# A change to a kernel

A Trainium2 kernel in raw Bass. Each change is traced through the code before it is run; then its result is given, and at the end why.

## The inputs

From the reference program:

~~~python
D_MODEL = 1024
BATCH = 1
SEQ = 512
DEPTH = 2
DEC_BATCH = 8
DEC_SEQ = 4
PAST_LEN = 4096
PAGE_SIZE = 128
HG_HEADS = 4
HG_DK = 128
HG_DV = 128
GLA_HEADS = 4
GLA_DK = 64
GLA_DV = 128
GLA_RANK = 16
GLA_GATE_NORM = 16.0
ML_HEADS = 4
ML_DK = 128
ML_DV = 128
N_BRANCH = 3
BRANCH_W = 512
D_FF = 2816
CHUNK = 64
EPS = 1e-6
NEG_BIG = -1e30
_SPLIT_SIZES = (
    HG_HEADS * HG_DK, HG_HEADS * HG_DK, HG_HEADS * HG_DV, HG_HEADS * HG_DV,
    GLA_HEADS * GLA_DK, GLA_HEADS * GLA_DK, GLA_HEADS * GLA_DV, GLA_HEADS * GLA_DV,
    GLA_RANK,
    ML_HEADS * ML_DK, ML_HEADS * ML_DK, ML_HEADS * ML_DV, ML_HEADS * ML_DV,
    ML_HEADS, ML_HEADS,
    N_BRANCH * D_MODEL,
)
D_IN = int(sum(_SPLIT_SIZES))
_SPLIT_IDX = [int(v) for v in np.cumsum(_SPLIT_SIZES)[:-1]]
kernel_name = "hybrid_hgrn2_gla_mlstm_macaron_step"
_drawn_inputs = setup_inputs
def setup_inputs(seed: int = 0) -> dict:
    key = jax.random.key(seed)
    ks = jax.random.split(key, 32)
    nrm = lambda k, shape, scale: jax.random.normal(k, shape, jnp.float32) * scale
    gain = lambda k, shape: 1.0 + nrm(k, shape, 0.02)
    hd = (DEPTH, DEC_BATCH)
    return {
        "x_prompt": nrm(ks[0], (BATCH, SEQ, D_MODEL), 1.0),
        "x_sample": nrm(ks[1], (DEC_BATCH, DEC_SEQ, D_MODEL), 1.0),
        "state_hgrn": nrm(ks[2], hd + (HG_HEADS, HG_DK, HG_DV), 0.5),
        "state_gla": nrm(ks[3], hd + (GLA_HEADS, GLA_DK, GLA_DV), 1.0),
        "state_mlstm_C": nrm(ks[4], hd + (ML_HEADS, ML_DK, ML_DV), 0.5),
        "state_mlstm_n": nrm(ks[5], hd + (ML_HEADS, ML_DK), 0.5),
        "state_mlstm_m": nrm(ks[6], hd + (ML_HEADS,), 1.0),
        "ffn1_norm": gain(ks[7], (DEPTH, D_MODEL)),
        "ffn1_w_up": nrm(ks[8], (DEPTH, D_MODEL, 2 * D_FF), D_MODEL ** -0.5),
        "ffn1_w_down": nrm(ks[9], (DEPTH, D_FF, D_MODEL), D_FF ** -0.5),
        "mix_norm": gain(ks[10], (DEPTH, D_MODEL)),
        "w_in": nrm(ks[11], (DEPTH, D_MODEL, D_IN), D_MODEL ** -0.5),
        "hgrn_lb_raw": nrm(ks[12], (DEPTH, HG_HEADS * HG_DK), 0.1),
        "hgrn_out_norm": gain(ks[13], (DEPTH, HG_DV)),
        "gla_w_gate_lr": nrm(ks[14], (DEPTH, GLA_RANK, GLA_HEADS * GLA_DK), GLA_RANK ** -0.5),
        "gla_b_gate": nrm(ks[15], (DEPTH, GLA_HEADS * GLA_DK), 0.1),
        "gla_out_norm": gain(ks[16], (DEPTH, GLA_DV)),
        "mlstm_b_i": nrm(ks[17], (DEPTH, ML_HEADS), 0.1),
        "mlstm_b_f": jnp.linspace(3.0, 6.0, ML_HEADS, dtype=jnp.float32)[None, :] + nrm(ks[18], (DEPTH, ML_HEADS), 0.1),
        "mlstm_out_norm": gain(ks[19], (DEPTH, ML_DV)),
        "w_branch": nrm(ks[20], (DEPTH, N_BRANCH, BRANCH_W, D_MODEL), BRANCH_W ** -0.5),
        "w_out": nrm(ks[21], (DEPTH, D_MODEL, D_MODEL), D_MODEL ** -0.5),
        "ffn2_norm": gain(ks[22], (DEPTH, D_MODEL)),
        "ffn2_w_up": nrm(ks[23], (DEPTH, D_MODEL, 2 * D_FF), D_MODEL ** -0.5),
        "ffn2_w_down": nrm(ks[24], (DEPTH, D_FF, D_MODEL), D_FF ** -0.5),
        "final_norm": gain(ks[25], (D_MODEL,)),
    }
def setup_inputs(seed=0):
    import zlib
    import numpy as np
    out = dict(_drawn_inputs(seed))
    spreads = {}
    factors = {'ffn1_norm': 2.777,
     'hgrn_out_norm': 17.89,
     'gla_out_norm': 20.216,
     'mlstm_out_norm': 23.489,
     'ffn2_norm': 5.245,
     'final_norm': 7.84}
    for name, (base, spread) in spreads.items():
        noise = np.random.default_rng([zlib.crc32(name.encode()), seed]).standard_normal(out[name].shape)
        drawn = base * np.exp(spread * noise) if base else spread * noise
        out[name] = jnp.asarray(drawn.astype(out[name].dtype))
    for name, factor in factors.items():
        out[name] = (out[name] * factor).astype(out[name].dtype)
    return out
~~~

## The kernel

This version passes the check below. Parts that the changes do not touch are left out, as marked.

~~~python
import itertools
import numpy as np
from contextlib import ExitStack
import concourse.bass as bass
from concourse import mybir
F32, F32R, U8 = mybir.dt.float32, mybir.dt.float32r, mybir.dt.uint8
ALU = mybir.AluOpType
ACT = mybir.ActivationFunctionType
P = 128
D_MODEL, D_FF, DEPTH = 1024, 2816, 2
SEQ, DEC_B, DEC_T = 512, 8, 4
SMP = DEC_B * DEC_T
TOK = SEQ + SMP
HALF = TOK // 2
KT = D_MODEL // P
HEADS, CH = 4, 128
# ... lines 17 to 23 left out
FF_BLOCK = 8
# ... lines 25 to 27 left out
HALF_FAST, FAST = FF_TILES // 2 - 1, FF_TILES - 2
# ... lines 29 to 51 left out
PIECES = FFN2_D0 + FFN_PIECES
TILE_BASE = [EXTRA + l * TILES for l in range(DEPTH)]
PIECE_BASE = [EXTRA + l * STREAM for l in range(DEPTH)]
# ... lines 55 to 61 left out
PG = {"next ffn1": 0, "mix": 8, "ffn2": 16}
P_HN, P_BG, P_BI, P_BF, P_LR = 24, 27, 29, 30, 31
NPAR = P_LR + 256
C_ID, C_DIAG, C_NEG = 0, 128, 256
C_NEGS = C_NEG + 128
C_SEL = C_NEGS + 32
C_BM = C_SEL + 512
NCONST = C_BM + 8
# ... lines 70 to 80 left out
def weave(tiles, steps, keep=2):
# ... lines 82 to 133 left out
DRAM_AT = {p: dram_of(x) for p, x in zip(PIECE_AT, TILE_LIST)}
# ... lines 135 to 155 left out
class Chain:
    def __init__(self, eng, sem):
        self.eng, self.sem, self.base, self.n = eng, sem, ONE, 0
    def did(self, ins):
        ins.then_inc(self.sem, 1)
        self.n += 1
    def sync(self):
        self.eng.wait_ge(self.sem, self.base + self.n)
    def link(self, ins):
        self.did(ins)
        self.sync()
def build(nc, wst, xT, par_d, lb_d, const_d, lvm_d, fg_d, st_h, st_g, st_c, st_n, st_m,
          yT, p_h, p_g, p_c, p_n, s_h, s_g, s_c, s_n, s_m, x_keep):
    ctx = ExitStack()
    with ctx:
        top = [(nc.sbuf_base + 31) // 32 * 32]
        def sb(name, shape, dt=F32, at=None):
            size = 1 if dt == U8 else 4
            for d in shape[1:]:
                size *= d
            if at is None:
                at = top[0]
                top[0] += (size + 31) // 32 * 32
            return nc.alloc_sbuf_tensor_at(name, shape, dt, offset=at), at
        X, X_at = sb("X", [P, KT, TOK])
        Hh, _ = sb("Hh", [P, KT, TOK], F32R)
        Hl, _ = sb("Hl", [P, KT, TOK], F32R)
# ... lines 183 to 196 stand in the diff
        tmp, tmp_at = sb("tmp", [P, 6, TOK])
        vblk, _ = sb("vblk", [2 * SMP, 512], at=tmp_at + 3 * TOK * 4)
        qm, _ = sb("qm", [P, DEC_B * (SMP + DEC_T)], at=tmp_at + 4 * TOK * 4)
        nPb, _ = sb("nPb", [P, HEADS, NCH - 1, SMP], at=tmp_at + 5 * TOK * 4)
        qnS, _ = sb("qnS", [P, HEADS, SMP], at=tmp_at + 5 * TOK * 4 + HEADS * (NCH - 1) * SMP * 4)
        osb, _ = sb("osb", [P, P], at=tmp_at + 4 * TOK * 4 + DEC_B * (SMP + DEC_T) * 4)
# ... lines 203 to 208 stand in the diff
        nst, nst_at = sb("nst", [SMP + HEADS, P])
        nS, _ = sb("nS", [P, SMP])
        nP, _ = sb("nP", [P, HEADS, NCH])
        nO, _ = sb("nO", [P, SMP + HEADS])
        nOt, _ = sb("nOt", [SMP + HEADS, P], at=nst_at)
        m0, _ = sb("m0", [HEADS, DEC_B])
        mO, _ = sb("mO", [HEADS, 1 + DEC_B])
        mch, _ = sb("mch", [HEADS, 1 + NCH])
# ... lines 217 to 220 left out
        att, att_at = sb("att", [P, 4, TOK])
        gates, gates_at = sb("gates", [P, KT, TOK])
        vts, vts_at = sb("vts", [2 * SMP, 4, P])
# ... lines 224 to 229 stand in the diff
        Ah, f1 = sb("Ah", [P, FF_BLOCK, TOK], F32R, arena)
        Al, f2 = sb("Al", [P, FF_BLOCK, TOK], F32R, arena + FF_BLOCK * TOK * 4)
        Mh, _ = sb("Mh", [P, KT, TOK], F32R, b_at)
        Ml, _ = sb("Ml", [P, KT, TOK], F32R, b_at + KT * TOK * 4)
        pair, _ = sb("pair", [P, 4, 512], at=vts_at)
        Sh, _ = sb("Sh", [P, 7, 512], F32R, kbuf_at)
        Sl, _ = sb("Sl", [P, 7, 512], F32R, kbuf_at + 7 * 512 * 4)
        wsum, _ = sb("wsum", [P, 3, 512], at=kbuf_at + 14 * 512 * 4)
        assert gates_at + KT * TOK * 4 == kbuf_at + 17 * 512 * 4
        hx_at = X_at + KT * TOK * 4
        gained, _ = sb("gained", [P, KT, TOK], at=hx_at)
# ... lines 241 to 243 left out
        tx, _ = sb("tx", [P, 2, FF_BLOCK, TOK], at=f1)
# ... lines 245 to 249 left out
        KB = [kbuf[:, :, :], R1[1][:, 2:4, :], R1[2]]
# ... lines 251 to 254 left out
        dps = [ctx.enter_context(nc.psum_tensor(f"dense{i}", [P, 2, 512], F32)) for i in range(2)]
        SA = ctx.enter_context(nc.psum_tensor("SA", [P, 2, 512], F32))
        SB = ctx.enter_context(nc.psum_tensor("SB", [P, 2, 512], F32))
        def sem(name):
            return ctx.enter_context(nc.semaphore(name))
# ... lines 260 to 265 left out
        consts_in = sem("consts_in")
# ... lines 267 to 283 left out
        norm_h, norm_hi, norm_lo = sem("norm_h"), sem("norm_hi"), sem("norm_lo")
        pre_hi, pre_lo, hq_mul = sem("pre_hi"), sem("pre_lo"), sem("hq_mul")
        ffn_hi, ffn_lo = sem("ffn_hi"), sem("ffn_lo")
# ... lines 287 to 293 stand in the diff
        dve_began = sem("dve_began")
        row_x = sem("row_x")
        row_y = sem("row_y")
# ... lines 297 to 312 left out
        stack = const[:, C_DIAG:C_DIAG + SMP]
        own = const[0:2 * SMP, C_DIAG + SMP:C_DIAG + SMP + 4]
# ... lines 315 to 318 left out
        def f32(ap):
            return ap.bitcast(F32)
# ... lines 321 to 327 left out
        def hidden_at(i, a, b):
            at = a + 2 - b * FF_BLOCK
# ... lines 330 to 334 left out
        def _(sp):
# ... lines 336 to 349 left out
            def load_seven(f, i):
# ... lines 351 to 356 left out
                at, n = gate_piece(f, i), (f - 1) * FAST + i
# ... lines 358 to 361 left out
                sp.dma_start(slot(A11), wst[at, :, 0:512]).then_inc(a11_in, 16)
# ... lines 363 to 365 left out
                sp.dma_start(slot(A12), wst[at, :, 512:1024]).then_inc(a12_in, 16)
# ... lines 367 to 369 left out
                sp.dma_start(slot(A22), wst[at + 1, :, 512:1024]).then_inc(a22_in, 16)
# ... lines 371 to 396 left out
            for L in range(DEPTH):
# ... lines 398 to 401 left out
                for p in range(MIX_PIECES):
                    at, source = PIECE_BASE[L] + (MIX_P0 + p), L * PIECES + (MIX_D0 + DRAM_AT[p])
# ... lines 404 to 407 left out
                    if p in SINGLE:
                        half = slice(SINGLE[p] * 512, SINGLE[p] * 512 + 512)
                        sp.wait_ge(raw_free, at + 1)
# ... lines 411 to 418 left out
        def _(pool):
            pool.sem_inc(w_used, RING - 1)
            pool.sem_inc(q_lo_pool, ONE)
            def split(p, pair, j, cols, parts=(0, 1)):
# ... lines 423 to 425 left out
                for q in range(2):
# ... lines 427 to 433 left out
                    pool.tensor_tensor(Wl[:, j, cs], raw[:, j, cs], f32(Wh[:, j, cs]), ALU.subtract).then_inc(glink, 1)
# ... lines 435 to 439 left out
            def chunk(f, c):
                i0, i1 = FAST_AT[c], FAST_AT[c + 1]
                at, n0, n1 = gate_piece(f, i0), (f - 1) * FAST + i0, (f - 1) * FAST + i1
# ... lines 443 to 488 left out
            def half_ffn(p0):
                c = 0
                for b, nf in enumerate((FF_BLOCK, FF_BLOCK, FF_LAST)):
# ... lines 492 to 494 left out
                    for i in range(1 if b == 0 else 0, nf // 2):
# ... lines 496 to 498 left out
                        for q, src in ((S3, pair[:, 2, :]), (S4, wsum[:, 2, :]), (A22, pair[:, 3, :])):
                            pool.wait_ge(q_hi, (HALF_AT[b] + i) * 7 + (q + 1))
                            pool.tensor_tensor(Sl[:, q, :], src, f32(Sh[:, q, :]), ALU.subtract).then_inc(q_lo_pool, 1)
# ... lines 502 to 530 left out
        def _(pe):
            def dense(p, t, ring, slot, use, hi, lo, k0, nk, first=None, part=None, opens=None, last=1, ks=None,
# ... lines 533 to 535 left out
                for k in ks or (range(nk) if part is None else range(part * nk // 2, (part + 1) * nk // 2)):
# ... lines 537 to 541 left out
                    for n, (w, x) in enumerate(((Wh, hi), (Wh, lo), (Wl, hi))):
                        for a in range(2):
                            mm = pe.matmul(dps[slot][:, a, 0:HALF], w[:, ring, w0:w0 + 128],
# ... lines 545 to 549 left out
                if part != 0 and (ks is None or ks[-1] == nk - 1):
                    mm.then_inc(tile_done, last)
            def rms(n):
                last = n == 3 * DEPTH
                pe.wait_ge(ssq_ready, n + 1)
                for a in range(2):
                    mm = pe.matmul(SB[:, a, 0:HALF], ones[:, :], tmp[:, 3, a * HALF:(a + 1) * HALF],
                                   start=True, stop=not last)
                if last:
                    pe.wait_ge(sq_in, n * KT + KT)
                    for a in range(2):
                        mm = pe.matmul(SB[:, a, 0:HALF], ones[:, :], tmp[:, 5, a * HALF:(a + 1) * HALF],
                                       start=False, stop=True)
                mm.then_inc(rms_sum, 1)
            def ffn(L, t0, p0, norm_no, which):
# ... lines 565 to 570 left out
                def fast(i):
# ... lines 572 to 575 left out
                    for q, out, opens, copied, read, x in (
# ... lines 577 to 594 left out
                        for k in range(4):
                            for m, (w, xs) in enumerate(((Sh, x[0]), (Sh, x[1]), (Sl, x[0]))):
                                mm = pe.matmul(out, w[:, q, k * 128:(k + 1) * 128], xs[:, k, :],
                                               start=(opens and k == 0 and m == 0), stop=(k == 3 and m == 2),
                                               skip_group_check=True)
                        mm.then_inc(prod_done, 1)
# ... lines 601 to 633 left out
            def sample_products(br):
                for hh in range(HEADS):
                    mm = pe.matmul(SB[0:SMP, 0, hh * SMP:(hh + 1) * SMP], KB[br][:, kt(br, hh), SEQ:TOK],
                                   R0[br][:, hh, SEQ:TOK], start=True, stop=True)
                return mm
            def state_query(L, br, h, out):
                n = st_no(br, h)
                pe.wait_ge(st_in[n % 2], L * 80 + 16 * (n // 2 + 1))
                pe.sem_inc(step_began, 1)
# ... lines 643 to 653 left out
            def step(L, s):
# ... lines 655 to 658 left out
                pe.sem_inc(step_began, 1)
                mm = None
                Q, K, V = R0[br], KB[br], R2[br]
# ... lines 662 to 667 stand in the diff
                            mm = pe.matmul(bank[:, a, 0:HALF], par[0:16, P_LR + i * 128:P_LR + (i + 1) * 128],
                                           glr[:, a * HALF:(a + 1) * HALF], start=True, stop=True)
                elif kind == "cols":
                    pe.wait_ge(row_x, L + 1)
                    pe.wait_ge(row_e, L + 1)
                    pe.sem_inc(step_began, 1)
# ... lines 674 to 679 left out
                    pe.sem_inc(step_began, 1)
                    mm = tpose(SB[:, 0, 0:SMP], nst[0:SMP, :], ident[0:SMP, 0:SMP])
                elif kind == "v":
                    for i in range(2):
                        for c in range(NCH):
                            tpose(SA[:, i, c * CH:(c + 1) * CH], V[:, 2 * h + i, c * CH:(c + 1) * CH], ident)
                        mm = both(SB[0:2 * SMP, 0, i * P:(i + 1) * P], V[:, 2 * h + i, SEQ:TOK], ident)
                elif kind == "d":
                    for i in range(2):
                        hh = 2 * h + i
                        for c in range(NCH):
                            cs = slice(c * CH, (c + 1) * CH)
                            mm = pe.matmul(SA[:, i, cs], K[:, kt(br, hh), cs], Q[:, hh, cs], start=True, stop=True)
                    if h == 0:
                        mm = sample_products(br)
                elif kind == "lv":
                    bs, hf = 1 << h, 1 << (h - 1)
                    for hh in range(0, HEADS, 2 if br == 1 else 1):
                        for c in range(NCH):
                            col = (hh % 2) * 256 + c * 64
                            if br == 1:
                                qs = Q[:, hh:hh + 2, c * CH:(c + 1) * CH].rearrange("p h (n b) -> p h n b", b=bs)
                                o = SA[:, hh // 2, :].rearrange("p (h n) -> p h n", h=2)
                                for s0 in range(0, CH, bs) if hf >= 32 else (0,):
                                    e, n = (s0 + hf, 1) if hf >= 32 else (CH, CH // bs)
                                    o0 = c * 64 + s0 // bs * hf
                                    mm = pe.matmul(o[s0:e, :, o0:o0 + n * hf].rearrange("p h (n b) -> p h n b", b=hf),
# ... lines 707 to 709 left out
                            if hf >= 32:
                                for s0 in range(0, CH, bs):
                                    o0 = col + s0 // bs * hf
                                    mm = pe.matmul(SA[s0:s0 + hf, hh // 2, o0:o0 + hf],
# ... lines 714 to 717 left out
                            q = Q[:, hh, c * CH:(c + 1) * CH].rearrange("p (n b) -> p n b", b=bs)[:, :, hf:bs]
                            mm = pe.matmul(SA[:, hh // 2, col:col + 64], K[:, kt(br, hh), c * CH:(c + 1) * CH],
                                           q, start=True, stop=True)
                    if h <= S_LEVELS:
                        mm = sample_products(br)
                elif kind == "a":
                    for c in range(NCH):
# ... lines 725 to 735 stand in the diff
                        if h == 0:
                            for c in range(NCH):
                                mm = tpose((SA, SB)[i // 2][:, i % 2, c * CH:(c + 1) * CH],
# ... lines 739 to 741 left out
                    if h == 1:
                        mm = state_query(L, br, 0, SA[:, 1, 0:P])
                elif kind == "u":
                    for hh in range(HEADS):
                        for c in range(NCH):
                            cs = slice(c * CH, (c + 1) * CH)
                            if br == 1:
                                e = 64 * (hh % 2)
                                mm = pe.matmul(SA[e:e + 64, hh // 2, cs], Tk[:, hh // 2, c * CH + e:c * CH + e + 64],
                                               V[:, hh, cs], start=True, stop=True)
                            else:
                                mm = pe.matmul((SA, SB)[hh // 2][:, hh % 2, cs], Tk[:, hh, cs], V[:, hh, cs],
                                               start=True, stop=True)
                elif kind == "un":
                    for hh in range(HEADS):
                        for c in range(NCH):
# ... lines 758 to 764 stand in the diff
                    heads = [(hh, slice(hh * SMP, (hh + 1) * SMP)) for hh in range(HEADS)]
                    for hh, g in heads:
                        pe.matmul(SA[g, 0, :], ones[:, 0:SMP], att[:, hh, 0:SEQ], start=True, stop=False,
                                  skip_group_check=True)
                    for c in range(1, NCH):
                        for hh, g in heads:
                            cs = slice(c * CH, (c + 1) * CH)
                            pe.matmul(SA[g, 0, cs], nPb[:, hh, c - 1, :], Q[:, hh, cs], start=False, stop=True,
                                      skip_group_check=True)
                    for hh, g in heads:
                        pe.matmul(SA[g, 1, 0:SMP], ones[:, 0:SMP], qnS[:, hh, :], start=True, stop=False,
                                  skip_group_check=True)
                    for hh, g in heads:
# ... lines 778 to 786 stand in the diff
                        cs = slice(c * CH, (c + 1) * CH)
                        pe.matmul(SA[:, 0, cs], V[:, h, cs], att[:, h, cs], start=True, stop=(c == 0))
                        if c:
                            ps = slice((c - 1) * CH, c * CH)
                            pe.matmul(SA[:, 0, cs], K[:, kt(br, h), ps], Q[:, h, cs], start=False, stop=True)
                    mm = pe.matmul(SA[:, 1, 0:SMP], osb[:, :], stack, start=True, stop=True)
                elif kind == "z":
# ... lines 794 to 801 left out
                    for a in range(2):
                        mm = pe.matmul(SA[:, a, 0:HALF], ones[:, :], tmp[:, 2, a * HALF:(a + 1) * HALF],
                                       start=True, stop=True)
                    if h < HEADS - 1:
# ... lines 806 to 812 stand in the diff
            for L in range(DEPTH):
                ffn(L, FFN1_T0[L], FFN1_T0[L], L * 3, 0)
                for s in ORDER:
# ... lines 816 to 837 left out
        def _(act):
# ... lines 839 to 843 left out
            def act_norm(n):
# ... lines 845 to 849 left out
                act.activation(tmp[:, 2, :], tmp[:, 2, :], ACT.Exp, scale=-0.5).then_inc(rs_ready, 1)
            def mix_norm(L):
                def hi(k):
                    act.wait_ge(norm_h, L * KT + (k + 1))
                    act.activation(Hh[:, k, :], tmp[:, k % 2, :], ACT.Copy).then_inc(norm_hi, 1)
# ... lines 855 to 863 left out
            def high(f, i, q):
# ... lines 865 to 868 left out
                act.activation(Sh[:, q, :], slot(q), ACT.Copy).then_inc(q_hi, 1)
# ... lines 870 to 872 left out
            def ffn(L, t0, norm_no, which):
# ... lines 874 to 876 left out
                def products(i, a, b, ahead=True):
# ... lines 878 to 882 left out
                    act.activation(tmp[:, 3, 0:HALF], SA[:, 0, 0:HALF], ACT.Copy).then_inc(prod_copy, 1)
# ... lines 884 to 888 left out
                    act.activation(tmp[:, j, HALF:TOK], SB[:, 0, 0:HALF], ACT.Copy).then_inc(prod_copy, 1)
# ... lines 890 to 898 left out
                    act.activation(Ah[:, hidden_at(i, a, b), :], tmp[:, j:j + 1, :], ACT.Copy).then_inc(ffn_hi, 1)
# ... lines 900 to 903 left out
                def combined_hi(g):
                    act.wait_ge(t_sum, f * 8 + 4 * g + 4)
                    act.activation(Th[which][:, 2 * g:2 * g + 2, :, :].rearrange("p k a b -> p k (a b)"),
                                   tx[:, :, 4 + 2 * g:6 + 2 * g, :].rearrange("p k a b -> p k (a b)"),
                                   ACT.Copy).then_inc(t_hi, 1)
# ... lines 909 to 913 left out
                for b, nf in enumerate((FF_BLOCK, FF_BLOCK, FF_LAST)):
                    if b == 0:
                        for j in range(2):
# ... lines 917 to 923 left out
                            act.activation(Ah[:, j:j + 1, :], tmp[:, j:j + 1, :], ACT.Copy).then_inc(ffn_hi, 1)
                        if f == 0:
                            act.wait_ge(lvm_done, 1)
                    if alternate:
                        with act.Fori(1 if b == 0 else 0, nf // 2) as i:
                            n = HALF_AT[b] + i
                            for q, src in ((A11, pair[:, 0, :]), (S2, wsum[:, 1, :]), (S1, wsum[:, 0, :]),
# ... lines 931 to 937 left out
                                act.activation(Sh[:, q, :], src, ACT.Copy).then_inc(q_hi, 1)
# ... lines 939 to 942 left out
                            act.activation(tmp[:, 3, 0:HALF], SA[:, 0, 0:HALF], ACT.Copy).then_inc(prod_copy, 1)
                            act.wait_ge(slot_free[1], ONE + use)
                            act.activation(Ah[:, bass.ds(i * 2, 1), :], tmp[:, 0:1, :], ACT.Copy).then_inc(ffn_hi, 1)
                            act.wait_ge(prod_done, 7 + n * 7 + 3)
                            act.activation(tmp[:, 1, HALF:TOK], SB[:, 0, 0:HALF], ACT.Copy).then_inc(prod_copy, 1)
# ... lines 948 to 951 left out
                            act.activation(Ah[:, bass.ds(i * 2 + 1, 1), :], tmp[:, 1:2, :], ACT.Copy).then_inc(ffn_hi, 1)
# ... lines 953 to 959 left out
                    if b == 0 and f == 0:
                        act.preload_act_table_set(LN_EXP)
                        act.wait_ge(const_ready, 1)
                        act.activation(lbt[:, 8:16], lbt[:, 8:16], ACT.Exp).then_inc(const_ready, 1)
# ... lines 964 to 974 left out
            def square_and_hi(dst, m, g0, slot, use, done):
# ... lines 976 to 980 left out
                act.activation(dst[:, m, :], X[:, m, :], ACT.Copy,
                               scale=par[:, g0 + m:g0 + m + 1]).then_inc(done, 1)
# ... lines 983 to 989 left out
            def gain(m):
                act.activation(gained[:, m, :], X[:, m, :], ACT.Copy, scale=fg[:, m:m + 1]).then_inc(norm_hi, 1)
            def tile_wait(L, t):
                act.wait_ge(tile_done, ONE + TILE_BASE[L] + (MIX_T0 + t + 1))
            def tile(L, t):
# ... lines 995 to 1013 left out
                elif t in range(HI, HF) or t in range(GK, GG) or t in range(GV, G0) or ML_AT.get(t, 12) < 12:
# ... lines 1015 to 1027 left out
                    act.activation(halves(dst), ps, ACT.Copy, scale=scale).then_inc(free, 1)
# ... lines 1029 to 1035 left out
            def dma_state(L, i, store):
# ... lines 1037 to 1040 left out
                else:
                    d, v = (s_c, st_c), (lambda a: a[L, :, i - 6, :, :].rearrange("b d v -> d b v"))
                if store:
# ... lines 1044 to 1054 stand in the diff
                no = L * NSTEPS + STEP_NO[s]
                Q, K, V, Tk, O = R0[br], KB[br], R2[br], KTOK[br], OB[br]
                if kind in ("rows", "z"):
# ... lines 1058 to 1060 left out
                if kind == "rows":
# ... lines 1062 to 1073 left out
                    act.activation(rows[0:4, 2, :], rows[0:4, 2, :], ACT.Ln, bias=1.0).then_inc(row_y, 1)
# ... lines 1075 to 1078 left out
                elif kind == "a":
                    act.wait_ge(d_exp, (L * HEADS + h) + 1)
                    act.activation(att[:, h, 0:SEQ], att[:, h, 0:SEQ], ACT.Exp).then_inc(e_exp, 1)
                    act.activation(att[0:SMP, h, SEQ:TOK], att[0:SMP, h, SEQ:TOK], ACT.Exp).then_inc(e_exp, 1)
# ... lines 1083 to 1102 left out
                elif kind == "ns":
                    ch.link(act.activation(nOt[:, :], SA[0:SMP + HEADS, 0, 0:P], ACT.Copy))
                    act.dma_start(s_n[L, :, :], nOt[0:SMP, :]).then_inc(out_sem, 16)
                    act.dma_start(p_n[L, :, :], nOt[SMP:SMP + HEADS, :]).then_inc(out_sem, 16)
# ... lines 1107 to 1129 left out
                elif kind == "z":
# ... lines 1131 to 1134 left out
                    act.activation(tmp[:, 5, :], tmp[:, 5, :], ACT.Exp, scale=-0.5).then_inc(h_rs, 1)
# ... lines 1136 to 1138 left out
                    act.activation(OH[br][:, h, :], O[:, h, :], ACT.Copy).then_inc(h_hi, 1)
# ... lines 1140 to 1142 left out
                ch.sync()
                act.sem_inc(act_step, 1)
            act.preload_act_table_set(LN_EXP)
# ... lines 1146 to 1154 stand in the diff
                act.wait_ge(x_in[m // 2], 16)
                act.activation(Hh[:, m, :], X[:, m, :], ACT.Copy,
                               scale=parL[:, DEPTH - 1, m:m + 1]).then_inc(norm_hi, 1)
            for m in range(KT):
                act.activation(gates[:, m, :], X[:, m, :], ACT.Square).then_inc(sq_in, 1)
            for L in range(DEPTH):
# ... lines 1161 to 1167 left out
                for s in ORDER:
# ... lines 1169 to 1175 left out
                    elif s[0] == "out":
                        act.dma_start(s_m[L, :, :], mO[:, :]).then_inc(out_sem, 16)
                        act.wait_ge(x_store, L * 16 + 16)
                        for m in range(KT + 1):
                            if m < KT:
                                act.wait_ge(mg_f, (L * KT + m) + 1)
                                act.activation(Hh[:, m, :], X[:, m, :], ACT.Copy).then_inc(mg_hi, 1)
                            if m:
                                act.wait_ge(mg_lo, L * KT + m)
# ... lines 1185 to 1190 stand in the diff
                act.wait_ge(st_out[0], (L + 1) * 80)
                act.wait_ge(st_out[1], (L + 1) * 80)
                act.wait_ge(pe_step, ONE + (L + 1) * NSTEPS)
# ... lines 1194 to 1207 left out
        def _(dve):
# ... lines 1209 to 1214 left out
            TT, TS, STT = dve.tensor_tensor, dve.tensor_scalar, dve.scalar_tensor_tensor
# ... lines 1216 to 1226 left out
            def scaled_lo(dst, hi, m, g, n, his=norm_hi, los=norm_lo):
                dve.wait_ge(his, n * KT + (m + 1))
                STT(dst[:, m, :], X[:, m, :], g, f32(hi[:, m, :]), ALU.mult, ALU.subtract).then_inc(los, 1)
            def mix_norm(L):
                n, g0, rs = L * 3 + 1, PG["mix"], tmp[:, 2, :]
# ... lines 1232 to 1236 left out
                def lo(k):
                    dve.wait_ge(norm_hi, n * KT + (k + 1))
                    TT(Hl[:, k, :], tmp[:, k % 2, :], f32(Hh[:, k, :]), ALU.subtract).then_inc(norm_lo, 1)
# ... lines 1240 to 1260 left out
            def low(f, i, q):
                dve.wait_ge(q_hi, (PAIR0[f] + i) * 7 + (q + 1))
                TT(Sl[:, q, :], slot(q), f32(Sh[:, q, :]), ALU.subtract).then_inc(q_lo, 1)
            def bounds():
# ... lines 1265 to 1271 stand in the diff
                ch.did(TT(lbt[:, 12:16], b, lbt[:, 16:20], ALU.subtract))
                ch.sync()
                dve.sem_inc(const_ready, 1)
                dve.wait_ge(const_ready, 2)
                ch.link(TT(lbt[:, 16:20], lbt[:, 8:12], lbt[:, 12:16], ALU.add))
                ch.link(dve.reciprocal(lbt[:, 16:20], lbt[:, 16:20]))
                ch.did(TT(lbt[:, 8:12], lbt[:, 8:12], lbt[:, 16:20], ALU.mult))
                ch.did(TT(lbt[:, 12:16], lbt[:, 12:16], lbt[:, 16:20], ALU.mult))
                ch.sync()
                ch.link(TT(lbs[:, 1, :], lbt[:, 8:12], lbt[:, 12:16], ALU.add))
                ch.did(TT(lbs[:, 0, :], lbt[:, 8:12], lbt[:, 8:12], ALU.subtract))
                ch.did(TT(lbs[:, 1, :], lbs[:, 1, :], lbt[:, 8:12], ALU.subtract))
# ... lines 1284 to 1295 stand in the diff
                ch.link(TS(lbc[:, 4:8], lbc[:, 0:4], -1.0, 1.0, ALU.mult, ALU.add))
                dve.sem_inc(dve_began, 1)
            def ffn(L, t0, norm_no, which):
                rs = halves(tmp[:, 2, :])
                h0, h1 = slice(0, HALF), slice(HALF, TOK)
                def combined(g):
# ... lines 1302 to 1304 left out
                    TT(A[:, :, h0], A[:, :, h0], A[:, :, h1], ALU.subtract).then_inc(t_sum, 1)
                    dve.wait_ge(t_sum, base + 1)
                    TT(A[:, :, h1], A[:, :, h1], B[:, :, h1], ALU.subtract).then_inc(t_sum, 1)
# ... lines 1308 to 1310 left out
                    TT(B[:, :, h0], B[:, :, h1], B[:, :, h0], ALU.subtract).then_inc(t_sum, 1)
                def combined_lo(g):
                    dve.wait_ge(t_hi, f * 2 + g + 1)
                    TT(Tl[which][:, 2 * g:2 * g + 2, :, :].rearrange("p k a b -> p k (a b)"),
                       tx[:, :, 4 + 2 * g:6 + 2 * g, :].rearrange("p k a b -> p k (a b)"),
                       f32(Th[which][:, 2 * g:2 * g + 2, :, :]).rearrange("p k a b -> p k (a b)"),
                       ALU.subtract).then_inc(t_lo, 1)
# ... lines 1318 to 1328 left out
                def hidden_lo(f, j, at):
                    dve.wait_ge(ffn_hi, f + 1)
                    TT(Al[:, at, :], tmp[:, j:j + 1, :], f32(Ah[:, at, :]), ALU.subtract).then_inc(ffn_lo, 1)
                def weights(n):
# ... lines 1333 to 1341 left out
                    for q, src in ((A11, pair[:, 0, :]), (S2, wsum[:, 1, :]), (S1, wsum[:, 0, :]),
                                   (A12, pair[:, 1, :])):
                        dve.wait_ge(q_hi, n * 7 + (q + 1))
                        TT(Sl[:, q, :], src, f32(Sh[:, q, :]), ALU.subtract).then_inc(q_lo, 1)
# ... lines 1346 to 1349 left out
                def products(i, a, b, ahead=True):
# ... lines 1351 to 1356 left out
                    TT(U[:, h1], SA[:, 1, h0], U[:, h0], ALU.subtract).then_inc(prod_read, 1)
# ... lines 1358 to 1364 left out
                    TT(V[:, h0], SA[:, 1, h0], U[:, h0], ALU.subtract).then_inc(prod_read, 1)
                    dve.wait_ge(prod_copy, n * 2 + 2)
                    dve.wait_ge(prod_read, 5 + n * 5 + 3)
                    TT(V[:, h1], V[:, h0], V[:, h1], ALU.subtract).then_inc(pair_mid, 1)
# ... lines 1369 to 1371 left out
                    TT(U[:, h1], SB[:, 0, h0], U[:, h1], ALU.subtract).then_inc(prod_read, 1)
# ... lines 1373 to 1380 left out
                    TT(V[:, h0], V[:, h0], SB[:, 1, h0], ALU.subtract).then_inc(prod_read, 1)
# ... lines 1382 to 1390 left out
                for b, nf in enumerate((FF_BLOCK, FF_BLOCK, FF_LAST)):
# ... lines 1392 to 1406 left out
                    if alternate:
                        with dve.Fori(1 if b == 0 else 0, nf // 2) as i:
# ... lines 1409 to 1415 left out
                            TT(tmp[:, 3, h1], SA[:, 1, h0], tmp[:, 3, h0], ALU.subtract).then_inc(prod_read, 1)
# ... lines 1417 to 1421 left out
                            TT(tmp[:, 1, h0], SA[:, 1, h0], tmp[:, 3, h0], ALU.subtract).then_inc(prod_read, 1)
                            dve.wait_ge(prod_copy, n * 2 + 2)
                            dve.wait_ge(prod_read, 5 + n * 5 + 3)
                            TT(tmp[:, 1, h1], tmp[:, 1, h0], tmp[:, 1, h1], ALU.subtract).then_inc(pair_mid, 1)
                            product(n, 6)
                            TT(tmp[:, 3, h1], SB[:, 0, h0], tmp[:, 3, h1], ALU.subtract).then_inc(prod_read, 1)
# ... lines 1428 to 1433 left out
                            TT(tmp[:, 1, h0], tmp[:, 1, h0], SB[:, 1, h0], ALU.subtract).then_inc(prod_read, 1)
# ... lines 1435 to 1475 left out
            def tile(L, t):
# ... lines 1477 to 1492 left out
                elif t == SMALL:
# ... lines 1494 to 1499 left out
                    dve.sem_inc(lr_used, 2)
# ... lines 1501 to 1524 left out
            def stabiliser(L):
# ... lines 1526 to 1545 left out
                ch.link(TT(sv[2], sv[2], m0b, ALU.max))
# ... lines 1547 to 1550 left out
                for c in range(NCH):
                    cs, e = slice(c * CH, (c + 1) * CH), (c + 1) * CH - 1
                    ch.did(TS(r[0:4, 1, cs], r[0:4, 2, cs], -1.0, mch[:, c:c + 1], ALU.mult, ALU.add))
# ... lines 1554 to 1560 stand in the diff
                w = TOK if l <= S_LEVELS else SEQ
                bs, hf = 1 << l, 1 << (l - 1)
                def bl(ap):
                    return ap[:, :, 0:w].rearrange("p h (n b) -> p h n b", b=bs)
                T = R1[br] if br == 0 else R1[1][:, 0:2, :]
                for e in range(1 if br == 0 else 2):
                    n, ps, hs = (P, slice(0, P), slice(0, 4)) if br == 0 else (64, slice(64 * e, 64 * e + 64),
# ... lines 1568 to 1581 left out
            def step(L, s):
# ... lines 1583 to 1588 left out
                if kind == "rows":
# ... lines 1590 to 1592 left out
                elif kind == "cols":
                    ch.did(dve.tensor_copy(colG[:, :], SA[:, 0, 0:16]))
                    ch.did(dve.tensor_copy(colW[:, :], SA[:, 0, 32:48]))
# ... lines 1596 to 1601 stand in the diff
                              ident.unsqueeze(1).unsqueeze(1).to_broadcast([P, 2, NCH, CH]), ALU.mult))
                    if h == 0:
                        ch.did(TT(att[0:SMP, :, SEQ:TOK],
                                  SB[0:SMP, 0, 0:4 * SMP].rearrange("p (h t) -> p h t", t=SMP),
                                  ident[0:SMP, 0:SMP].unsqueeze(1).to_broadcast([SMP, 4, SMP]), ALU.mult))
# ... lines 1607 to 1639 left out
                elif kind == "a":
# ... lines 1641 to 1652 left out
                    dve.wait_ge(e_exp, (L * HEADS + h) * 2 + 2)
# ... lines 1654 to 1687 left out
                elif kind == "o":
# ... lines 1689 to 1693 left out
                    if br == 2:
                        g = slice(h * SMP, (h + 1) * SMP)
                        dve.wait_ge(num_sq, (L * HEADS + h) * 2 + 2)
                        ch.did(STT(tmp[g, 2, :], wrow[g, :], HUGE, tmp[g, 2, :], ALU.min, ALU.add))
                elif kind == "z":
# ... lines 1699 to 1711 left out
                    TT(OL[br][:, h, :], O[:, h, :], f32(OH[br][:, h, :]), ALU.subtract).then_inc(h_lo, 1)
# ... lines 1713 to 1737 left out
            def merged_lo(L, m):
                dve.wait_ge(mg_hi, (L * KT + m) + 1)
                TT(Hl[:, m, :], X[:, m, :], f32(Hh[:, m, :]), ALU.subtract).then_inc(mg_lo, 1)
            ch.did(dve.memset(ones[:, :], 1.0))
# ... lines 1742 to 1747 stand in the diff
            for m in range(KT):
                dve.wait_ge(x_in[m // 2], 16)
                scaled_lo(Hl, Hh, m, parL[:, DEPTH - 1, m:m + 1], 0)
            for n in (4, 2, 1):
                dve.wait_ge(sq_in, KT)
                dst = gates[:, 0:n, :] if n > 1 else tmp[:, 3:4, :]
                ch.link(TT(dst, gates[:, 0:n, :], gates[:, n:2 * n, :], ALU.add))
# ... lines 1755 to 1796 left out
def weight_stream(a):
    out = np.zeros((DEPTH, PIECES, P, 8, P), np.float32)
    for l in range(DEPTH):
        n = 0
        def put(tiles, at=0):
# ... lines 1802 to 1815 left out
        at = np.cumsum([0] + sizes)
# ... lines 1817 to 1861 left out
def kernel(**inputs):
# ... lines 1863 to 1867 left out
    par = np.zeros((P, DEPTH, P_LR), np.float32)
# ... lines 1869 to 1876 left out
    const, lvm = constants()
# ... lines 1878 to 1912 left out
~~~

## The check

Each version is built for the chip and then run in the instruction-level simulator with its race detector on. The run must end, and the outputs must be finite and agree with the reference within bounds. A version can fail by a data race, a semaphore race, a deadlock, NaN or inf, wrong values, a read of memory that it has not written, or a refusal by the build. The simulator fills memory that was never written with NaN and refuses most reads of bytes that still belong to an earlier tile.

## Change 1, to the kernel above

~~~diff
--- before.py
+++ after.py
@@ -183,14 +183,16 @@
         raw, _ = sb("raw", [P, RAW, 1024])
         Wh, _ = sb("Wh", [P, RING, 1024], F32R)
         Wl, _ = sb("Wl", [P, RING, 1024], F32R)
-        const, _ = sb("const", [P, NCONST])
+        const, const_at = sb("const", [P, C_SEL])
+        selr, _ = sb("selr", [P, HEADS], F32R, const_at + (C_DIAG + 40) * 4)
         ones, _ = sb("ones", [P, P])
         par, _ = sb("par", [P, NPAR])
         parL, _ = sb("parL", [P, DEPTH, 31])
         lvm, _ = sb("lvm", [P, LEVELS * P], U8)
-        lbs, _ = sb("lbs", [P, DEPTH, 4])
-        lbc, _ = sb("lbc", [P, 8])
-        lbt, _ = sb("lbt", [P, 24])
+        lbs, _ = sb("lbs", [P, DEPTH, 4], at=const_at + (C_DIAG + 48) * 4)
+        lbc, _ = sb("lbc", [P, 8], at=const_at + (C_DIAG + 56) * 4)
+        lbt, _ = sb("lbt", [P, 24], at=const_at + (C_DIAG + 64) * 4)
+        bmask, _ = sb("bmask", [P, DEC_B], at=const_at + (C_DIAG + 88) * 4)
         fg, _ = sb("fg", [P, KT])
         epsc, _ = sb("epsc", [P, 2])
         wn, _ = sb("wn", [P, KT])
@@ -203,6 +205,7 @@
         dec, _ = sb("dec", [P, HEADS, NCH])
         decs, _ = sb("decs", [P, HEADS, DEC_B])
         wrow, _ = sb("wrow", [P, TOK])
+        wparts, _ = sb("wparts", [P, TOK], F32R)
         colG, _ = sb("colG", [P, 16])
         colW, _ = sb("colW", [P, 16])
         colS, _ = sb("colS", [2 * SMP, 8])
@@ -224,6 +227,7 @@
         kts, _ = sb("kts", [2 * SMP, 4, P])
         sst = [sb("sst0", [P, DEC_B, P])[0], sb("sst1", [P, DEC_B, P], at=tmp_at)[0]]
         rows, _ = sb("rows", [P, 6, TOK], at=gates_at)
+        row_hi, _ = sb("row_hi", [P, TOK], F32R, gates_at + 2 * TOK * 4)
         glr, _ = sb("glr", [16, TOK], at=gates_at + 6 * TOK * 4)
         oh = [sb("ohA", [P, 4, TOK], F32R, a_at)[0], sb("ohB", [P, 4, TOK], F32R, b_at)[0]]
         olo = [sb("olA", [P, 4, TOK], F32R, a_at + 8 * TOK * 4)[0], sb("olB", [P, 4, TOK], F32R, b_at + 8 * TOK * 4)[0]]
@@ -287,7 +291,7 @@
         sig_done = sem("sig_done")
         x_store = sem("x_store")
         la_1, la_2, la_3 = sem("la_1"), sem("la_2"), sem("la_3")
-        lr_used = sem("lr_used")
+        lr_used, lr_in = sem("lr_used"), sem("lr_in")
         pe_step, dve_step, act_step = sem("pe_step"), sem("dve_step"), sem("act_step")
         step_began = sem("step_began")
         split_began = sem("split_began")
@@ -662,6 +666,8 @@
                 Tk, att_ = KTOK[br], att
                 if kind == "rows":
                     pe.wait_ge(lr_used, L * 2 + 1)
+                    pe.wait_ge(lr_in, L * 16 + 16)
+                    pe.sem_inc(step_began, 1)
                     for i in range(2):
                         for a in range(2):
                             bank = (SA, SB)[i]
@@ -725,11 +731,12 @@
                         cs = slice(c * CH, (c + 1) * CH)
                         pe.matmul(SA[:, 1, cs], K[:, h, cs], Q[:, h, cs], start=True, stop=True)
                     pe.matmul(SB[0:SMP, 0, 32:64], K[:, h, SEQ:TOK], Q[:, h, SEQ:TOK], start=True, stop=True)
-                    s0, s1 = sel(0, h), sel(1, h)
-                    pe.matmul(SA[:, 0, :], s0, wrow[0:4, 0:SEQ], start=True, stop=True)
-                    pe.matmul(SB[0:SMP, 0, 0:32], s0[:, 0:SMP], wrow[0:4, SEQ:TOK], start=True, stop=True)
-                    pe.matmul(SB[:, 1, :], s1, wrow[32:36, 0:SEQ], start=True, stop=True)
-                    mm = pe.matmul(SB[:, 0, 64:96], s1, wrow[32:36, SEQ:TOK], start=True, stop=True)
+                    g0, g1 = slice(0, 36), slice(64, 100)
+                    s0, s1 = (selr[g, h:h + 1].to_broadcast([36, P]) for g in (g0, g1))
+                    pe.matmul(SA[:, 0, :], s0, wparts[g0, 0:SEQ], start=True, stop=True)
+                    pe.matmul(SB[0:SMP, 0, 0:32], s0[:, 0:SMP], wparts[g0, SEQ:TOK], start=True, stop=True)
+                    pe.matmul(SB[:, 1, :], s1, wparts[g1, 0:SEQ], start=True, stop=True)
+                    mm = pe.matmul(SB[:, 0, 64:96], s1, wparts[g1, SEQ:TOK], start=True, stop=True)
                 elif kind == "k":
                     nt = 2 if br == 1 else 4
                     for i in range(nt):
@@ -758,7 +765,7 @@
                             pe.matmul(SA[:, 0, hh * 4 + c:hh * 4 + c + 1], Tk[:, hh, c * CH:(c + 1) * CH],
                                       ones[:, 0:1], start=True, stop=True)
                         mm = pe.matmul(SA[:, 0, 64 + hh * 8:72 + hh * 8], kts[0:SMP, hh, :],
-                                       const[0:SMP, C_BM:C_BM + 8], start=True, stop=True)
+                                       bmask[0:SMP, :], start=True, stop=True)
                 elif kind == "ns":
                     mm = tpose(SA[0:SMP + HEADS, 0, 0:P], nO[:, :], ident)
                 elif kind == "den":
@@ -778,9 +785,9 @@
                         pe.matmul(SA[g, 1, 0:SMP], ones[0:SMP, 0:SMP], att[0:SMP, hh, SEQ:TOK], start=False, stop=True,
                                   skip_group_check=True)
                     for hh, g in heads:
-                        pe.matmul(SB[g, 0, :], sel(2, hh)[:, 0:SMP], wrow[64:68, 0:SEQ], start=True, stop=True)
+                        pe.matmul(SB[g, 0, :], sel(2, hh), wrow[64:68, 0:SEQ], start=True, stop=True)
                     for hh, g in heads:
-                        mm = pe.matmul(SB[g, 1, 0:SMP], sel(2, hh)[:, 0:SMP], wrow[64:68, SEQ:TOK], start=True,
+                        mm = pe.matmul(SB[g, 1, 0:SMP], sel(2, hh), wrow[64:68, SEQ:TOK], start=True,
                                        stop=True)
                 elif kind == "o":
                     for c in range(NCH):
@@ -806,7 +813,7 @@
                         mm = state_query(L, br, h + 1, SA[:, 0, HALF:HALF + P])
                 mm.then_inc(pe_step, 1)
             def sel(q, h):
-                return const[32 * q:32 * q + 4, C_SEL + h * 128:C_SEL + (h + 1) * 128]
+                return stack[32 * q:32 * q + 4, h:h + 1].to_broadcast([4, SMP])
             pe.sem_inc(tile_done, ONE)
             pe.sem_inc(pe_step, ONE)
             pe.sem_inc(prod_done, 7)
@@ -1044,11 +1051,16 @@
                     act.dma_start(v(d[0]), sst[i % 2][:, :, :]).then_inc(st_out[i % 2], 16)
                 else:
                     act.dma_start(sst[i % 2][:, :, :], v(d[1])).then_inc(st_in[i % 2], 16)
+            def gate_weights(L):
+                act.dma_start(par[0:16, P_LR:NPAR],
+                              const_d[96:112, C_SEL + L * 256:C_SEL + (L + 1) * 256]).then_inc(lr_in, 16)
             def exps(L):
                 act.wait_ge(row_x, L + 1)
-                ch.did(act.activation(wrow[32:36, :], rows[0:4, 1, :], ACT.Exp))
+                ch.did(act.activation(rows[0:4, 1, :], rows[0:4, 1, :], ACT.Exp))
                 ch.did(act.activation(wrow[64:68, :], rows[0:4, 3, :], ACT.Exp, scale=-1.0))
                 ch.link(act.activation(rows[0:4, 5, :], rows[0:4, 0, :], ACT.Exp))
+                ch.link(act.activation(row_hi[0:4, :], rows[0:4, 1, :], ACT.Copy))
+                ch.link(act.activation(wparts[64:68, :], f32(row_hi[0:4, :]), ACT.Copy))
                 act.sem_inc(row_e, 1)
             def step(L, s):
                 kind, br, h = s
@@ -1146,9 +1158,12 @@
             act.dma_start(parL[:, :, :], par_d).then_inc(par_in, 16)
             for i in range(4):
                 act.dma_start(X[:, 2 * i:2 * i + 2, :], xT[:, 2 * i:2 * i + 2, :]).then_inc(x_in[i], 16)
-            act.dma_start(const[:, :], const_d).then_inc(consts_in, 16)
+            act.dma_start(const[:, C_ID:C_DIAG], const_d[:, C_ID:C_DIAG]).then_inc(consts_in, 16)
+            act.dma_start(const[:, C_NEG:C_SEL], const_d[:, C_NEG:C_SEL]).then_inc(consts_in, 16)
+            act.dma_start(bmask[:, :], const_d[:, C_BM:C_BM + DEC_B]).then_inc(consts_in, 16)
             act.dma_start(kbuf[:, 0:2, 0:448], lvm_d).then_inc(consts_in, 16)
             act.dma_start(lbt[:, 0:8], lb_d).then_inc(consts_in, 16)
+            gate_weights(0)
             act.dma_start(fg[:, :], fg_d).then_inc(consts_in, 16)
             act.wait_ge(par_in, 16)
             for m in range(KT):
@@ -1185,6 +1200,8 @@
                                 act.dma_start(X[:, m - 1, :], x_keep[:, m - 1, :]).then_inc(x_back[m - 1], 16)
                     elif s[0] == "exps":
                         exps(L)
+                        if L + 1 < DEPTH:
+                            gate_weights(L + 1)
                     elif s[0] not in ONE_SIDED:
                         step(L, s)
                 act.wait_ge(out_sem, (L + 1) * (16 * 13))
@@ -1265,7 +1282,9 @@
                 for j in range(4):
                     ch.did(dve.tensor_copy(stack[j * SMP:(j + 1) * SMP, :], ident[0:SMP, 0:SMP]))
                 for j in range(2):
-                    ch.did(dve.tensor_copy(own[j * SMP:(j + 1) * SMP, :], const[0:SMP, C_BM + 4 * j:C_BM + 4 * j + 4]))
+                    ch.did(dve.tensor_copy(own[j * SMP:(j + 1) * SMP, :], bmask[0:SMP, 4 * j:4 * j + 4]))
+                ch.sync()
+                ch.did(dve.tensor_copy(selr[:, :], stack[:, 0:HEADS]))
                 a, b = lbt[:, 0:4], lbt[:, 4:8]
                 ch.link(TT(lbt[:, 16:20], a, b, ALU.max))
                 ch.did(TT(lbt[:, 8:12], a, lbt[:, 16:20], ALU.subtract))
@@ -1284,12 +1303,10 @@
                 ch.sync()
             def layer_constants(L):
                 if L == 0:
-                    dve.wait_ge(consts_in, 64)
+                    dve.wait_ge(consts_in, 96)
                     dve.tensor_copy(lvm[:, :].rearrange("p (a b) -> p a b", a=2), kbuf[:, 0:2, 0:448]).then_inc(lvm_done, 1)
                     dve.wait_ge(lvm_done, 1)
-                lr = C_SEL + L * 256
                 ch.did(dve.tensor_copy(par[:, 0:31].unsqueeze(1), parL[:, L:L + 1, :]))
-                ch.did(dve.tensor_copy(par[0:16, P_LR:NPAR], const[96:112, lr:lr + 256]))
                 ch.sync()
             def layer_bounds(L):
                 ch.link(dve.tensor_copy(lbc[:, 0:4].unsqueeze(1), lbs[:, L:L + 1, :]))
@@ -1554,7 +1571,8 @@
                     ch.did(TS(r[0:4, 0, cs], r[0:4, 4, cs], r[0:4, 2, e:e + 1], None, ALU.subtract))
                 ch.did(TT(sv[1], m0b, sv[2], ALU.subtract))
                 ch.did(TT(sv[0], sv[4], sv[2][:, :, 3:4].to_broadcast([HEADS, DEC_B, DEC_T]), ALU.subtract))
-                ch.did(TS(wrow[0:4, :], r[0:4, 2, :], -1.0, None, ALU.mult))
+                ch.link(TS(wparts[0:4, :], r[0:4, 2, :], -1.0, None, ALU.mult))
+                ch.did(STT(wparts[32:36, :], r[0:4, 2, :], -1.0, f32(wparts[0:4, :]), ALU.mult, ALU.subtract))
                 ch.sync()
                 dve.sem_inc(row_x, 1)
             def qkt_update(br, l):
@@ -1596,6 +1614,7 @@
                     ch.did(dve.tensor_copy(colS[:, 0:4], SA[0:2 * SMP, 1, 0:4]))
                     ch.did(dve.tensor_copy(colS[:, 4:8], SA[0:2 * SMP, 1, 32:36]))
                     ch.did(dve.tensor_copy(nS[:, :], SB[:, 0, 0:SMP]))
+                    ch.did(TT(wparts[96:100, :], rows[0:4, 1, :], f32(row_hi[0:4, :]), ALU.subtract))
                 elif kind == "d":
                     a = att[:, 2 * h:2 * h + 2, 0:SEQ].rearrange("p h (c t) -> p h c t", t=CH)
                     ch.did(TT(a, SA[:, :, :].rearrange("p h (c t) -> p h c t", t=CH),
@@ -1742,6 +1761,7 @@
             ch.did(dve.memset(epsc[:, 0:1], EPS))
             ch.did(dve.memset(epsc[:, 1:2], TINY))
             ch.did(dve.memset(wrow[:, :], 0.0))
+            ch.did(dve.memset(f32(wparts[:, :]), 0.0))
             dve.wait_ge(par_in, 16)
             ch.link(dve.tensor_copy(wn[:, :].unsqueeze(1), parL[:, DEPTH - 1:DEPTH, 0:KT]))
             dve.sem_inc(wn_in, 1)
~~~

### Trace

1. The diff, hunk by hunk.
- `const` shrinks to `C_SEL` = 416 columns. `selr` (F32R), `lbs`, `lbc`, `lbt` and `bmask` are placed inside it from `C_DIAG` + 40.
- New `wparts` [128, 544] F32R. New `row_hi` F32R over `rows[:, 2, :]`. New semaphore `lr_in`.
- PE "rows": waits `lr_in`, one more `step_began` increment.
- PE "a": operands become broadcast `selr` and `wparts`, 36 partitions from 0 and from 64.
- PE "un": reads `bmask`. PE "den" and `sel`: broadcast column of `stack`.
- ACT: `gate_weights` DMA into `par`; `exps` writes `rows[0:4, 1]` in place, then `row_hi`, then `wparts[64:68]`.
- ACT start: three DMAs replace one; `gate_weights(0)`; `gate_weights(L + 1)` after `exps`.
- DVE: `own` from `bmask`, copy into `selr`, `consts_in` wait 96, the `par` copy removed, hi/lo writes into `wparts`, fp32 memset of `wparts`.

2. Do the aliases in `const` overlap? Columns: `ident` 0..127, `stack` 128..159, `own` 160..163, `selr` 168..171, `lbs` 176..183, `lbc` 184..191, `lbt` 192..215, `bmask` 216..223, `C_NEG` from 256. All disjoint. The two `const` DMAs cover 0..127 and 256..415, and skip the aliased range. Byte offsets 672, 704, 736, 768, 864 are multiples of 4. Space: `const` loses (936 − 416) × 4 = 2080 bytes, `lbs`/`lbc`/`lbt` free 160, `wparts` adds 2176: 64 bytes less than before.

3. `consts_in`. Before: `const`, `kbuf`, `lbt`, `fg` = 4 × 16 = 64, equal to the old wait. After: two `const` parts, `bmask`, `kbuf`, `lbt`, `fg` = 6 × 16 = 96, equal to `dve.wait_ge(consts_in, 96)`. The wait is the full count, so no partial sum meets it. Other waiters on `consts_in`, if any, are left out.

4. `lr_in`. L = 0: `gate_weights(0)` gives 16, PE waits 0 × 16 + 16 = 16. L = 1: second DMA gives 32, PE waits 32. Can the second DMA overwrite `par[0:16, P_LR:NPAR]` while layer 0's "rows" matmuls read it? It is issued after `exps(0)`, which opens with `act.wait_ge(row_x, L + 1)`. `row_x` is raised at the end of `stabiliser`; the head of DVE "rows" (1583 to 1592), which would tie that to `pe_step`, is left out. DVE's copy now touches only `par[:, 0:31]`, disjoint from columns 31..286. The source `const_d[96:112, 416 + L*256 ...]` ends at 928 ≤ 936.

5. The new `pe.sem_inc(step_began, 1)` in "rows". It copies the form of "cols", where the increment follows two waits. It adds one count a layer, and no hunk alters a wait on `step_began`. The waiters, if any, are left out, so whether an absolute count shifts cannot be read; the question stays open.

6. `row_hi` against `rows[:, 2, :]`. Bytes `gates_at + 2*TOK*4` are `rows[:, 2]`, read by DVE in `stabiliser`, including the new `STT(wparts[32:36, :], r[0:4, 2, :], ...)`. These end in `ch.sync()` and `sem_inc(row_x, 1)`, and ACT waits `row_x` before writing, so DVE's reads are ordered. PE "cols" waits `row_e` and reads rows in lines 674 to 679, which are left out. If it reads plane 2 it now finds `row_hi`; plane 1 now holds its exponential. Not decidable from the print.

7. ACT chain in `exps`. Two `did`, then a `link`, whose `sync` waits for all three completions before `row_hi` reads `rows[0:4, 1]`. The next `link` orders `wparts[64:68]` after `row_hi`. `row_e` follows the last sync. DVE's `wparts[96:100]` in "cols" reads `rows[0:4, 1]` and `row_hi`, both at partition 0, behind PE "cols" (`pe.wait_ge(row_e, L + 1)`), whose PSUM result this step copies. `wrow[32:36]` and `wrow[0:4]` are no longer written; a remaining reader would see the memset zeros or "den" data. `STT(tmp[g, 2, :], wrow[g, :], ...)` reads after the hidden "den" evacuation.

8. Values. `stack[j*32 + r, c] = ident[r, c]`, and `selr = stack[:, 0:4]`. For g0 = 0..35, column h is 1 at partitions h and 32 + h; for g1 = 64..99, at 64 + h and 96 + h. So the matmul sums hi + lo, with rows 4..31 and 68..95 multiplied by 0 against memset zeros. `sel(2, hh)` = `stack[64:68, hh]` is one-hot on 64 + hh, broadcast to 32 columns, matching output `SB[g, 0, :]` of 32 partitions. The arithmetic agrees with the old selectors. `selr` is copied after `ch.sync()` on the `stack` copies.

9. Partition starts. DVE `STT` inputs `r[0:4, 2]` and `f32(wparts[0:4])` both start at 0, which the rule on two SBUF inputs in the Trainium skill, VectorE: DVE Perf Modes, requires; outputs start at 32, 64, 96. Matmul operands start together at 0 or 64 and span 36 rows, inside a 64-row half.

10. PSUM row tiles in "a". `SB[0:SMP, 0, 0:32]` is written from rows 0..35 and `SB[:, 0, 64:96]` from rows 64..99: one bank, shared quadrant 0, no wait between. The Trainium skill, PSUM — Partial Sum Buffer, says different row tiles may not write one bank together. The old code had the same pair with rows 0..3 and 32..35, and the same single matmul into bank `SB[:, 1]` between them. The tiles grow, the order does not change. A conflict is possible, not shown.

11. Operand dtypes of the "a" matmuls. Both operands are F32R. Who writes those bytes under that type? `selr`: DVE copy to F32R. `wparts[0:4]`, `[32:36]`, `[64:68]`, `[96:100]`: F32R outputs. Partitions 4..31 and 68..95 are read by the matmuls and have one writer only, `dve.memset(f32(wparts[:, :]), 0.0)`, which writes through the F32 view. Every printed F32R matmul operand in the passing kernel (`Hh`, `Hl`, `Sh`, `Sl`, `Wl`, `Ah`, `Al` among them) is written under the F32R name, and `f32(...)` appears only on inputs. This memset is the first F32 write into an F32R matmul operand. Whether the build demands a rounding producer the Trainium skill does not say.

12. Other new operand forms. The stationary operands `s0`, `s1`, `sel` now have free step 0 (`to_broadcast`); no printed matmul had one. `selr` also shares the byte range of `const`, which F32 DMAs write under another name, at other columns. Outputs `SB[0:SMP, ...]` with M = 32 in F32R are new too. The Trainium skill notes that float32r matmuls force all column groups; the output starts at partition 0, which fits.

13. Weighing. Counts, aliases and values close (steps 2, 3, 7, 8). Run-time doubts in steps 4, 5, 6 and 10 are possible only and hang on unprinted lines. The operand forms of steps 11 and 12 are printed, occur on every schedule, and would be met at build, before any run: an F32 memset feeding an F32R matmul, and zero-step stationary operands. A refusal by the build is the likeliest first failure, with a pass as the next likeliest outcome.

Verdict before the run: the build refuses it (chance of passing: 36 in 100).

### Result

The version failed with a data race.

~~~text
PsumBankConflict: PSUM bank conflict (core 0): PE WRITE(SB) and the earlier PE WRITE(SB) both use PSUM bank 6, partitions 0-31, and nothing orders them: the earlier instruction is PE instruction #6416 and engine PE is only synchronized with PE instructions through #6385. PSUM collision: two Tensor Engine matmuls from different row tiles (stationary operands at SBUF partitions 0 and 64, tiling mode 64x128) write the same PSUM bank quadrant (partitions 0-31 and 0-127) without ordering. The PE array runs different row tiles of one tiling mode concurrently; on trn2 this is NRT error 1004 (PSUM_COLLISION) at 4 or more fp32 columns per matmul and silently wrong sums at 1-2 columns.
Prior Instruction I-12545 :  PE Matmult out=[dt.float32@SB_set:[[1024, 32], [1, 32]]] in=[dt.float32r@wparts_77_set+512:[[544, 36], [1, 32]], dt.float32r@selr_56_set:[[4, 36], [0, 32]]] start_tensor_calc=True stop_tensor_calc=True tile_size=(64, 32) tile_position=(0, 0) 
Current Instruction I-12547 :  PE Matmult out=[dt.float32@SB_set+64:[[1024, 128], [1, 32]]] in=[dt.float32r@wparts_77_set+35328:[[544, 36], [1, 32]], dt.float32r@selr_56_set+256:[[4, 36], [0, 128]]] start_tensor_calc=True stop_tensor_calc=True tile_size=(64, 128) tile_position=(64, 0)  update:S[pe_step]++1
~~~

## Trying a fix

Step 10 found this pair. I-12545 is the `SB[0:SMP, 0, 0:32]` matmul, row tile 0; I-12547 is the `SB[:, 0, 64:96]` matmul, row tile 64. Both use bank 6 in tiling mode 64x128. The repair here supplies a PE wait on the first one's completion.

~~~diff
--- before.py
+++ after.py
@@ -299,4 +299,5 @@
         row_x = sem("row_x")
         row_y = sem("row_y")
+        low_rows = sem("low_rows")
         row_e = sem("row_e")
         st_upd = sem("st_upd")
@@ -735,6 +736,8 @@
                     s0, s1 = (selr[g, h:h + 1].to_broadcast([36, P]) for g in (g0, g1))
                     pe.matmul(SA[:, 0, :], s0, wparts[g0, 0:SEQ], start=True, stop=True)
-                    pe.matmul(SB[0:SMP, 0, 0:32], s0[:, 0:SMP], wparts[g0, SEQ:TOK], start=True, stop=True)
+                    pe.matmul(SB[0:SMP, 0, 0:32], s0[:, 0:SMP], wparts[g0, SEQ:TOK], start=True,
+                              stop=True).then_inc(low_rows, 1)
                     pe.matmul(SB[:, 1, :], s1, wparts[g1, 0:SEQ], start=True, stop=True)
+                    pe.wait_ge(low_rows, L * HEADS + h + 1)
                     mm = pe.matmul(SB[:, 0, 64:96], s1, wparts[g1, SEQ:TOK], start=True, stop=True)
                 elif kind == "k":
~~~

`low_rows` gains one count per head and layer, and the wait asks for `L * HEADS + h + 1`, the numbering that ACT uses with `d_exp`. The later bank 6 write then starts only after the row-tile-0 write has completed. Later increments follow each wait in PE order. The risks are one more semaphore and a second fault that the race hid, such as the `step_began` count or plane 2 of `rows`. A pass is more likely than not. Chance of passing: 80 in 100.

The patched version passed the check.

The run confirms that with the wait on `low_rows` no race is reported and the outputs agree; the patched version was not run on a chip. The patch cures the fault: the last row-64 write starts after the row-0 write into its bank has completed. It gives up their overlap and one semaphore, and keeps the whole change. That heads come in ascending `h` rests on `ORDER`, which is left out. No other printed place needs mending.

## Why change 1 failed

The rule is in the message and in the Trainium skill, PSUM — Partial Sum Buffer: different row tiles of one tiling mode must not write one bank quadrant unordered, disjoint columns included. The old pair was fp32 with 32 and 128 output partitions, so two different tiling modes likely protected it (not run). F32R operands, which by that page force all column groups, likely removed that. A chip may be harmed: at 32 columns the page gives error 1004.

The trace in hindsight. Step 10 found the pair and the rule, then let it go: "The tiles grow, the order does not change. A conflict is possible, not shown." It assumed that the old pair and the new pair stood alike, without comparing tiling modes. Step 12 held the missing fact, "float32r matmuls force all column groups", but closed it with "which fits". Joined to step 10, it likely puts both 36-row matmuls in one mode on rows 0 and 64.

Step 13 is false in saying that the doubt of step 10 hangs "on unprinted lines": both matmuls are printed and are issued unguarded on every schedule. The refusal forecast from steps 11 and 12 rested on no rule. The build accepted both forms, and the patched version passes with the `f32(wparts[:, :])` memset and the `to_broadcast` operands in place. The counts of steps 2 to 4 hold.

To carry over. When a change alters the dtype, row count or start partition of matmul operands, list the nearby matmuls by PSUM bank, quadrant, row tile and tiling mode, counting float32r as taking all column groups. Two row tiles of one mode writing one bank quadrant with no wait or explicit drain between them are a fault, even where a similar pair passed before.
